# A change to a kernel

A Trainium2 kernel in raw Bass. Each change is traced through the code before it is run; then its result is given, and at the end why.

## The inputs

From the reference program:

~~~python
D_MODEL = 1024
BATCH = 1
SEQ = 512
DEPTH = 1
N_HEADS = 8
N_KV_GROUPS = 2
GROUP_SIZE = N_HEADS // N_KV_GROUPS
HEAD_DIM = 64
NSA_WIDTH = N_HEADS * HEAD_DIM
KV_WIDTH = N_KV_GROUPS * HEAD_DIM
CMP_STRIDE = 16
CMP_BLOCK = 2 * CMP_STRIDE
CMP_HIDDEN = 256
SEL_BLOCK = 64
SEL_PER_CMP = SEL_BLOCK // CMP_STRIDE
N_SELECT = 16
WINDOW = 512
Q_BLOCK = 128
LRU_WIDTH = 512
LRU_BLOCKS = 8
LRU_BLOCK_DIM = LRU_WIDTH // LRU_BLOCKS
CONV_WIDTH = 4
LRU_C = 8.0
N_BUCKETS = 32
MAX_DISTANCE = 128
N_BRANCHES = 2
EPS = 1e-6
NEG = -1e30
FORCE_SCORE = 1e9
IN_SIZES = (NSA_WIDTH, 6 * KV_WIDTH, NSA_WIDTH, 3 * N_HEADS, LRU_WIDTH, LRU_WIDTH, N_BRANCHES * D_MODEL)
D_IN = NSA_WIDTH + 6 * KV_WIDTH + NSA_WIDTH + 3 * N_HEADS + LRU_WIDTH + LRU_WIDTH + N_BRANCHES * D_MODEL
M_HEADS = 4
M_HEAD_DIM = 128
M_WIDTH = M_HEADS * M_HEAD_DIM
CHUNK = 64
D_HEADS = 4
D_HEAD_DIM = 64
D_V_DIM = 2 * D_HEAD_DIM
D_WIDTH = D_HEADS * D_V_DIM
ROPE_THETA = 500000.0
ROPE_DIM = D_HEAD_DIM // 4
def setup_inputs(seed=0):
    out = dict(first_inputs(seed))
    for name, value in second_inputs(seed + 1).items():
        if name != "x":
            out[name + "_2"] = value
    return out
def setup_inputs(seed=0):
    import zlib
    import numpy as np
    out = dict(_drawn_inputs(seed))
    spreads = {}
    factors = {'q_norm_gain': 7.312,
     'k_norm_gain': 5.484,
     'cmp_b1': 7.085,
     'lru_ba': 8.0,
     'lru_bx': 8.0,
     'norm1_w_2': 6.824,
     'b_igate_2': 64.0,
     'conv_b_2': 57.942,
     'mlstm_norm_w_2': 5.03,
     'q_norm_w_2': 8.0,
     'k_norm_w_2': 8.0,
     'lam_q1_2': 64.0,
     'lam_k1_2': 64.0,
     'lam_q2_2': 8.0,
     'lam_k2_2': 8.0,
     'subln_w_2': 4.897,
     'norm2_w_2': 2.866,
     'b_rg_2': 6.79,
     'b_re_2': 5.318}
    for name, (base, spread) in spreads.items():
        noise = np.random.default_rng([zlib.crc32(name.encode()), seed]).standard_normal(out[name].shape)
        drawn = base * np.exp(spread * noise) if base else spread * noise
        out[name] = __import__('jax').numpy.asarray(drawn.astype(out[name].dtype))
    for name, factor in factors.items():
        out[name] = (out[name] * factor).astype(out[name].dtype)
    return out
~~~

## The kernel

This version passes the check below. Parts that the changes do not touch are left out, as marked.

~~~python
import numpy as np
import concourse.bass as bass
from concourse import mybir
F32 = mybir.dt.float32
I32 = mybir.dt.int32
U32 = mybir.dt.uint32
ALU = mybir.AluOpType
ACT = mybir.ActivationFunctionType
AX = mybir.AxisListType
S, D = 512, 1024
NT = 4
NEG = -1e30
# ... lines 13 to 19 left out
def constants():
# ... lines 21 to 23 left out
    parts["ident"] = (p == f)
# ... lines 25 to 60 left out
    def __init__(self, sem, step=1):
        self.sem, self.step, self.n, self.values = sem, step, 0, {}
    def up(self, *name):
        self.n += self.step
        self.values[name] = self.n
        return self.sem, self.step
    def at(self, *name):
        return self.sem, self.values.get(name, 0)
# ... lines 69 to 91 left out
    def wait_ge(self, sem, value):
        if self.seen.get(str(sem), 0) < value:
            self.e.wait_ge(sem, value)
            self.seen[str(sem)] = value
# ... lines 96 to 110 left out
def build(nc, A, out, CD, COFF, CSMALL):
    counts = []
    def sig(*names, step=1):
        made = [Count(nc.alloc_semaphore(n), step) for n in names]
        counts.extend(made)
        return made if len(made) > 1 else made[0]
    def sbuf(name, n):
        return nc.alloc_sbuf_tensor(name, [128, n], F32).ap()
    K = sbuf("K", CSMALL)
# ... lines 120 to 127 left out
    AN = sbuf("AN", AR)
# ... lines 129 to 137 left out
    def k(name):
        o, n = COFF[name]
        return K[:, o:o + n]
    xs = X.rearrange("p (i d) -> p i d", i=NT)
    hT = HT.rearrange("p (c t) -> p c t", c=8)
    ident, ones = k("ident"), k("ones")
# ... lines 144 to 215 left out
    MISC = AN[:, 21984:22552]
# ... lines 217 to 224 left out
    LM, LINE = AN[:, 18944:20992], AN[:, 8704:10752]
    flip, flips = MISC[:, 0:128], MISC[:, 128:256]
# ... lines 227 to 237 left out
    ACC = [MISC[:, 0:256], MISC[:, 256:512]]
# ... lines 239 to 241 left out
    xn2 = AN[:, 0:4096].rearrange("p (i d) -> p i d", i=NT)
    o = 0
    QM = area(2048).rearrange("p (c t) -> p c t", c=4)
    KM = area(2048).rearrange("p (c t) -> p c t", c=4)
    VA = area(4 * 516).rearrange("p (i h d) -> p i h d", i=4, h=4)
    OM = area(2048).rearrange("p (i d) -> p i d", i=4)
    QDR = area(2048).rearrange("p (i d) -> p i d", i=4)
    KDR = area(2048).rearrange("p (i d) -> p i d", i=4)
    VD = area(2048).rearrange("p (i d) -> p i d", i=4)
    QKDo = o
    QDT = area(2048).rearrange("p (c t) -> p c t", c=4)
    KDT = area(2048).rearrange("p (c t) -> p c t", c=4)
    PB2 = [area(512) for _ in range(4)]
    PT2 = [area(512) for _ in range(2)]
    CV = [area(516) for _ in range(2)]
    IG, LF, MR, CUM = (AN[0:4, QKDo + 512 * n:QKDo + 512 * (n + 1)] for n in range(4))
    MT2 = AN[:, QKDo:QKDo + 4096].rearrange("p (i c t) -> p c i t", i=4, c=8)
    TA, TB_ = PB2[0][0:4, :], PB2[1][0:4, :]
    ONE4 = PB2[2][0:4, :]
    EM = ONE4
    RA = [PB2[3], PT2[0], PT2[1], CV[0]]
    CI = CV[1][0:4, 0:512]
    SQ2 = VD.rearrange("p i d -> p (i d)")
    RT = [AN[:, QKDo + 2048 + 256 * n:QKDo + 2048 + 256 * (n + 1)].rearrange("p (i h f) -> p i h f", i=4, h=8)
          for n in range(4)]
    omf = OM.rearrange("p i d -> p (i d)")
    CB = [omf[:, 0:1030], WIQ[:, 3072:4102]]
    HM, HD = QDR, KDR
    kdr = KDR.rearrange("p i d -> p (i d)")
    WB = [kdr[:, 1280:1792], PB2[0]]
    SB = [kdr[:, 0:1280], omf[:, 0:1280]]
    SB2 = [CV[0][:, 0:512], CV[1][:, 0:512]]
    HMT, HDT = QM, KM
    half_t = [hT[:, 4 * a:4 * a + 4, 256 * b:256 * b + 256] for a in range(2) for b in range(2)]
    TS = [X[:, 1024 * n:1024 * n + 1024].rearrange("p (c t) -> p c t", c=4) for n in range(4)]
    WH = [[W[s][:, 1024 * x:1024 * x + 1024].rearrange("p (c f) -> p c f", c=4) for x in range(3)] for s in range(2)]
    WS = [[AN[:, QKDo + 5120 + 1536 * n + 512 * x:QKDo + 5632 + 1536 * n + 512 * x].rearrange("p (c f) -> p c f", c=4)
           for x in range(3)] for n in range(2)]
    WS0 = [[a[:, x, :].rearrange("p (c f) -> p c f", c=4) for x in range(3)] for a in (KM, QM)]
    P1C, U2, U3, U4 = ([SQ2[:, 1024 * n + 256 * x:1024 * n + 256 * x + 256] for n in range(2)] for x in range(4))
    offs = [0, 512, 896, 1152]
    msc = 128.0 ** -0.5
    o = 0
    smn[0] = mark
    XN = area(4096).rearrange("p (i d) -> p i d", i=4)
    XG = [XN[:, i, :] for i in range(4)]
    YO = [area(1024), GBC[:, 0:1024]]
    WR = area(8 * 36).rearrange("p (c n) -> p c n", c=8)
    LG = area(4 * 36).rearrange("p (i n) -> p i n", i=4)
    O1, O2 = (area(128).rearrange("p (i n) -> p i n", i=4) for _ in range(2))
    WRS = area(8 * 36).rearrange("p (c n) -> p c n", c=8)
    RBS = area(36)
    assert o <= 6160
    XGT = [HT[:, 1024 * n:1024 * n + 1024].rearrange("p (c t) -> p c t", c=8) for n in range(2)]
    AG = [HT[:, 2048 + 256 * n:2304 + 256 * n] for n in range(2)]
    AA = [HT[:, 2560 + 256 * n:2816 + 256 * n] for n in range(2)]
    AT = [HT[:, 3072 + 256 * n:3328 + 256 * n].rearrange("p (c t) -> p c t", c=2) for n in range(2)]
    XT3 = [HT[:, 0:2048].rearrange("p (i c t) -> p i c t", i=4, c=4),
           HT[:, 2048:3072].rearrange("p (i c t) -> p i c t", i=2, c=4)]
    R4, EL, TQ, EM2 = (YO[0][:, 32 * n:32 * n + 32] for n in range(4))
    PRE = [YO[0][:, 128 + 32 * n:160 + 32 * n] for n in range(NT)]
    TM = HT[:, 1152:1280].rearrange("p (i n) -> p i n", i=4)
    CH, CW = ([HT[:, a + 128 * n:a + 128 * n + 128].rearrange("p (i n) -> p i n", i=4) for n in range(2)] for a in (3072, 3328))
    RH = HT[:, 3584:4096].rearrange("p (n i r) -> p n i r", n=2, i=4)
    WE = [AN[:, a:a + 4096] for a in (6160, 10256, 18448)] + W[0:3] + [AN[:, 14352:18448], X, W[3]]
    NE = len(WE)
    outr = out.rearrange("a s d -> (a s) d")
    assert mark + 700 < 2700
    RB = small(36)
    LX = small(16).rearrange("p (i n) -> p i n", i=4)
    SS2, BS = small(8), small(4)
    G1, G2, G3, E1, E2, PGT = (small(4) for _ in range(6))
    CNT = small(32)
    RNK = small(8)
    MODP = small(16).rearrange("p (k c) -> p k c", k=2)
    TID, WPL = small(32).bitcast(U32), small(32)
    W0, W1 = small(4), small(4)
    EID, EF, XT, XE, TC, BASE = small(16), small(16), small(32), small(32), small(32), small(32)
    eidi = EID.bitcast(I32)
    FLAG = small(1)
    flagi = small(1).bitcast(I32)
    COL, ROW, WHOLE, NONE_ = (small(8) for _ in range(4))
    x_in = sig(*[f"x{i}_in" for i in range(NT)], step=16)
    consts_in, gain_in, line_in, rows_in, w2c_in, small_in, bd_in, bars_in, wr_in = sig(
        "consts_in", "gain_in", "line_in", "rows_in", "w2c_in", "small_in", "bd_in", "bars_in", "wr_in", step=16)
    line_out, line_back, xn_out = sig("line_out", "line_back", "xn_out", step=16)
    x_spilled = sig(*[f"x{i}_spilled" for i in range(NT)], step=16)
    x_back = sig(*[f"x{i}_back" for i in range(NT)], step=16)
    x_out = sig("x_half0_out", "x_half1_out", step=16)
    ring = sig(*[f"ring{i}_in" for i in range(4)], step=16)
    last_in = sig("last_chunks0_in", "last_chunks4_in", step=16)
    exp_in = sig(*[f"expert{i}_in" for i in range(NE)], step=16)
    mod_out, mod_back = sig("mod_out", "mod_back", step=16)
    part_in = sig("ada_half0_in", "ada_half1_in", step=16)
    b1_in = sig("b1_in", step=16)
    stage_in = sig(*[f"stage{i}_in" for i in range(4)], step=16)
    xg_in = sig(*[f"xg{i}_in" for i in range(4)], step=16)
    yo_out = sig(*[f"yo{i}_out" for i in range(2)], step=16)
    ones_set, norm_act, norm_dve = sig("ones_set", "norm_act", "norm_dve")
    hn_act, hn_dve, conv_dve, cmp_act, cmp_dve = sig("hn_act", "hn_dve", "conv_dve", "cmp_act", "cmp_dve")
    spl_act, spl_dve, rope_act, rope_dve = sig("spl_act", "spl_dve", "rope_act", "rope_dve")
    lru_act, lru_dve, gate_act = sig("lru_act", "lru_dve", "gate_act")
    sel_act, sel_dve = sig("sel_act", "sel_dve")
    max_dve = sig("max_dve")
    ada_dve, mod_dve = sig("ada_dve", "mod_dve")
    sg_act, mt_dve = sig("sigmoid_act", "mt_dve")
    res_dve, on_act, on_dve = sig("res_dve", "on_act", "on_dve")
    if_act, if_dve = sig("if_act", "if_dve")
    rot_act, rot_dve = sig("rot_act", "rot_dve")
    qk_dve, qk_act, set_dve = sig("qk_dve", "qk_act", "set_dve")
    set_act = sig("set_act")
    mw_dve, mw_act, den_act, den_dve, hm_act = sig("mw_dve", "mw_act", "den_act", "den_dve", "hm_act")
    dmax_dve, dexp_act, diff_dve, hd_act = sig("dmax_dve", "dexp_act", "diff_dve", "hd_act")
    om_act, om_dve = sig("om_act", "om_dve")
    rt_act, rt_dve = sig("rt_act", "rt_dve")
    moe_act, more_dve = sig("moe_act", "more_dve")
# ... lines 358 to 371 stand in the diff
                ("conv_w", A["conv_w"].rearrange("j (r c) -> (j r) c", c=128), 16),
                ("conv_b", r128(A["conv_b"]), 4), ("lru_ba", r128(A["lru_ba"]), 4),
                ("lru_bx", r128(A["lru_bx"]), 4), ("lam", r128(A["lru_lambda"]), 4),
                ("b1", A["cmp_b1"].rearrange("k (r c) -> (k r) c", c=128), 4),
                ("pe", A["cmp_pe"].rearrange("k (j u) d -> (k j) (u d)", u=2), 32)):
            pool.dma_start(ROWA[n:n + cnt, :], src).then_inc(*rows_in.up())
            n += cnt
        for src, cnt in ((A["q_norm_gain"].rearrange("(a d) -> a d", a=1), 1), (A["k_norm_gain"], 3)):
            for half in range(2):
                pool.dma_start(ROWA[n:n + cnt, 64 * half:64 * half + 64], src).then_inc(*rows_in.up())
            n += cnt
        pool.dma_start(ROWA[n:n + 8, :], A["c_2"].rearrange("a (r c) -> (a r) c", c=128)).then_inc(*rows_in.up())
        n = 0
        for src, cnt in (
                (A["norm1_w_2"].rearrange("a (r c) -> (a r) c", c=128), 8),
                (A["norm2_w_2"].rearrange("a (r c) -> (a r) c", c=128), 8),
                (A["conv_w_2"].rearrange("a j (r c) -> (a j r) c", c=128), 32),
                (A["conv_b_2"].rearrange("a (r c) -> (a r) c", c=128), 8),
                (A["subln_w_2"], 1), (A["mlstm_norm_w_2"][0], 4),
                (A["b_ada_2"].rearrange("a (r c) -> (a r) c", c=128), 48)):
            pool.dma_start(ROWB[n:n + cnt, :], src).then_inc(*rows_in.up())
            n += cnt
        for kk in range(2):
            pool.dma_start(w2c[:, kk], A["cmp_w2"][kk].rearrange("(c p) d -> p c d", p=128)).then_inc(*w2c_in.up())
        pool.dma_start(POSI.bitcast(I32), A["positions_2"].rearrange("a (i p) -> p (a i)", p=128),
                       allow_slow_non_contiguous=True).then_inc(*small_in.up())
        for n, nm in enumerate(("q_norm_w_2", "k_norm_w_2")):
            pool.dma_start(QKW[:, 64 * n:64 * n + 64],
                           bass.AP(A[nm].tensor, A[nm].offset, [[0, 128], [1, 64]])).then_inc(*small_in.up())
        for n, nm in enumerate(("lam_q1_2", "lam_k1_2", "lam_q2_2", "lam_k2_2")):
            pool.dma_start(LQ[0:1, 64 * n:64 * n + 64], A[nm]).then_inc(*small_in.up())
        for n, nm in enumerate(("b_igate_2", "b_fgate_2")):
            pool.dma_start(BIF[0:4, n:n + 1], A[nm].rearrange("a h -> h a"),
                           allow_slow_non_contiguous=True).then_inc(*small_in.up())
    def pe_norm(pe, wp):
        u = B.take(0, 8, "gain")
        wp.wait_ge(*gain_in.at())
        wp.wait_ge(*consts_in.at("ident"))
        pe.transpose(u.ap[:, 0:8], NG[0:8, :], ident[0:8, 0:8]).then_inc(*u.filled)
        for i in range(NT):
            for q in range(2):
                u = B.take(0, 8, "xT", i, q)
                wp.wait_ge(*u.free)
                wp.wait_ge(*norm_dve.at("xn", i))
                for c4 in range(4):
                    t = pe.transpose(u.ap[:, tile(c4)], xn1[:, i, tile(4 * q + c4)], ident)
                t.then_inc(*u.filled)
    def act_norm(act, wa):
        def turned(i):
            u = B.use("xT", i, 1)
            wa.wait_ge(*B.use("gain").out)
            wa.wait_ge(*u.full)
            for c4 in range(4):
                t = act.activation(hT[:, 4 + c4, tile(i)], u.ap[:, tile(c4)], ACT.Identity, scale=NGC[:, 4 + c4:5 + c4])
            t.then_inc(*u.read)
        for i in range(NT):
            wa.wait_ge(*x_in[i].at())
            act.activation(xn1[:, i, :], xs[:, i, :], ACT.Square, accum_out=SS[:, i:i + 1]).then_inc(*norm_act.up("sum", i))
# ... lines 430 to 437 stand in the diff
    def dve_norm(dve, wd):
        dve.memset(REL[32:33, :], 1.0).then_inc(*ones_set.up())
        u = B.use("gain")
        wd.wait_ge(*u.full)
        dve.tensor_copy(NGC, u.ap[:, 0:8]).then_inc(*u.read)
        def turned(i):
            u = B.use("xT", i, 0)
            wd.wait_ge(*B.use("gain").out)
            wd.wait_ge(*u.full)
            dve.tensor_tensor(hT[:, 0:4, tile(i)], u.ap.rearrange("p (c t) -> p c t", c=4), fv(NGC[:, 0:1], [[1, 4], [0, 128]]),
                              ALU.mult).then_inc(*u.read)
        for i in range(NT):
            wd.wait_ge(*norm_act.at("root", i))
            dve.reciprocal(RS[:, i:i + 1], RS[:, i:i + 1]).then_inc(*norm_dve.up("rs", i))
            wd.wait_ge(*norm_dve.at("rs", i))
            dve.tensor_scalar(xn1[:, i, :], xs[:, i, :], RS[:, i:i + 1], None, ALU.mult).then_inc(*norm_dve.up("xn", i))
            if i:
                turned(i - 1)
        turned(3)
    def wait_hT(w, i):
        w.wait_ge(*B.use("xT", i, 0).out)
        w.wait_ge(*B.use("xT", i, 1).out)
    def pe_line(pe, wp):
        for j in range(4):
            u = B.take(0, 8, "line", j)
            wp.wait_ge(*u.free)
            wp.wait_ge(*line_in.at())
            wp.wait_ge(*ones_set.at())
            wp.wait_ge(*consts_in.at())
            pe.matmul(u.ap[0:8, :], REL[0:33, :], LM[0:33, j * 512:(j + 1) * 512], start=True, stop=True).then_inc(*u.filled)
    def dve_line(dve, wd):
        for j in range(4):
            u = B.use("line", j)
            wd.wait_ge(*u.full)
            dve.tensor_copy(LINE[0:8, j * 512:(j + 1) * 512], u.ap[0:8, :]).then_inc(*u.read)
    def pool_line(pool, wg):
        for j in range(4):
            wg.wait_ge(*B.use("line", j).out)
        pool.dma_start(scr.rearrange("h a n -> h (a n)"), LINE[0:8, :]).then_inc(*line_out.up())
        wg.wait_ge(*line_out.at())
        pool.dma_start(REV.rearrange("p (h k) -> p h k", h=8),
                       bass.AP(scr.tensor, 1024 + 256, [[1, 128], [2048, 8], [1, 256]])).then_inc(*line_back.up())
        for r in range(4):
            pool.dma_start(BCT[31 * r:31 * r + 31],
                           bass.AP(scr.tensor, 2048 * r, [[16, 31], [4 * 2048, 2], [1, 512]])).then_inc(*line_back.up())
    def pe_bias(pe, wp):
        for j in range(4):
            u = B.take(0, 8, "b2", j)
            wp.wait_ge(*u.free)
            wp.wait_ge(*line_back.at())
            pe.matmul(u.ap, flip, REV[:, j * 512:(j + 1) * 512], start=True, stop=True).then_inc(*u.filled)
        for i in range(NT):
            u = B.take(0, 8, "bc", i)
            wp.wait_ge(*u.free)
            for g in range(2):
                t = pe.matmul(u.ap[:, g * 124:(g + 1) * 124], BCT[0:124, g, tile(i)], flips[0:124, 0:124], start=True, stop=True)
            t.then_inc(*u.filled)
    def pe_cols(pe, wp):
        u = B.take(0, 8, "cols")
        wp.wait_ge(*u.free)
        wp.wait_ge(*rows_in.at())
        pe.transpose(u.ap[:, 0:nA], ROWA[0:nA, :], ident[0:nA, 0:nA])
        pe.transpose(u.ap[:, 128:128 + nB], ROWB[0:nB, :], ident[0:nB, 0:nB]).then_inc(*u.filled)
    def act_bias(act, wa):
        wa.wait_ge(*consts_in.at())
        for j in range(4):
            u = B.use("b2", j)
            wa.wait_ge(*u.full)
            act.activation(B2[:, 2 * j:2 * j + 2, :].rearrange("p h k -> p (h k)"), u.ap, ACT.Copy, scale=-1.0).then_inc(*u.read)
        for i in range(NT):
            u = B.use("bc", i)
            wa.wait_ge(*u.full)
            act.activation(BC[:, i].rearrange("p h c -> p (h c)"), u.ap[:, 0:248], ACT.Copy).then_inc(*u.read)
    def dve_cols(dve, wd):
        wd.wait_ge(*consts_in.at())
        u = B.use("cols")
        wd.wait_ge(*u.full)
        dve.tensor_copy(COLA[:, 0:nA], u.ap[:, 0:nA])
        dve.tensor_copy(COLB[:, 0:nB], u.ap[:, 128:128 + nB]).then_inc(*u.read)
    def sp_kvq(sp, ws):
        sp.dma_start(wv(0, 8, 512), wsrc(w1in, 512, 512)).then_inc(*ring[0].up("kv"))
        sp.dma_start(wv(3, 8, 280)[:, :, 0:256], wsrc(w1in, 1024, 256)).then_inc(*ring[3].up("kw"))
        sp.dma_start(wv(3, 8, 280)[:, :, 256:280], wsrc(w1in, 1792, 24)).then_inc(*ring[3].up("kw"))
        sp.dma_start(wv(1, 8, 512), wsrc(w1in, 0, 512)).then_inc(*ring[1].up("q"))
        sp.dma_start(wv(2, 8, 512), wsrc(w1in, 1816, 512)).then_inc(*ring[2].up("u"))
    def pe_tokens(pe, wp, name, slot, nw, tiles=range(NT)):
        for i in tiles:
            u = B.take(0, 8, name, i)
            wp.wait_ge(*u.free)
            wp.wait_ge(*ring[slot].at(name))
            wait_hT(wp, i)
            for c in range(8):
                t = pe.matmul(u.ap[:, 0:nw], hT[:, c, tile(i)], wv(slot, 8, nw)[:, c, :], start=c == 0, stop=c == 7)
            t.then_inc(*u.filled)
    def act_kv(act, wa):
        for i in range(NT):
            u = B.use("kv", i)
            wa.wait_ge(*u.full)
            act.activation(KVD[:, i], fv(u.ap, [[64, 4], [0, 2], [1, 64]]), ACT.Copy)
            wa.wait_ge(*B.use("xT", 3, 0).out)
            act.activation(KV[:, i, 0:256], u.ap[:, 256:512], ACT.Copy).then_inc(*u.read)
    def act_q(act, wa):
        for i in range(NT):
            u = B.use("q", i)
            wa.wait_ge(*u.full)
            wa.wait_ge(*B.use("bc", 3).full)
            act.activation(QR[:, i, :].rearrange("p (r g d) -> p g r d", r=4, g=2),
                           u.ap.rearrange("p (g r d) -> p g r d", g=2, r=4), ACT.Copy).then_inc(*u.read)
    def act_kw(act, wa, tiles):
        for i in tiles:
            u = B.use("kw", i)
            wa.wait_ge(*u.full)
            act.activation(KV[:, i, 256:512], u.ap[:, 0:256], ACT.Copy)
            act.activation(SG[:, i, :], u.ap[:, 256:280], ACT.Copy).then_inc(*u.read)
    def act_headnorm(act, wa):
        wa.wait_ge(*B.use("q", 3).out)
        wa.wait_ge(*line_back.at())
        act.activation(SQ, QR.rearrange("p i d -> p (i d)"), ACT.Square).then_inc(*hn_act.up("q"))
        wa.wait_ge(*B.use("kw", 3).out)
        wa.wait_ge(*B.use("cols").out)
        for j, o0 in enumerate((0, 256)):
            act.activation(GBC[:, 512 * j:512 * j + 512].rearrange("p (i d) -> p i d", i=4), KV[:, :, o0:o0 + 128],
                           ACT.Square).then_inc(*hn_act.up("k", j))
        wa.wait_ge(*hn_dve.at("sum", 1))
        act.activation(HR, HS, ACT.Sqrt, bias=eps, scale=1.0 / 64).then_inc(*hn_act.up("root"))
    def dve_headnorm(dve, wd):
        wd.wait_ge(*hn_act.at("q"))
        dve.tensor_reduce(HS[:, 0:32], SQ.rearrange("p (n d) -> p n d", d=64), AX.X, ALU.add)
        for j in range(2):
            wd.wait_ge(*hn_act.at("k", j))
            dve.tensor_reduce(HS[:, 32 + 8 * j:40 + 8 * j], GBC[:, 512 * j:512 * j + 512].rearrange("p (n d) -> p n d", d=64),
                              AX.X, ALU.add).then_inc(*hn_dve.up("sum", j))
        wd.wait_ge(*hn_act.at("root"))
        dve.reciprocal(HR, HR).then_inc(*hn_dve.up("r"))
        wd.wait_ge(*hn_dve.at("r"))
        qv = QR.rearrange("p i (h d) -> p (i h) d", d=64)
        dve.tensor_tensor(qv, qv, fv(HR[:, 0:32], [[1, 32], [0, 64]]), ALU.mult).then_inc(*hn_dve.up("q"))
        for j, o0 in enumerate((0, 256)):
            v = KV[:, :, o0:o0 + 128].rearrange("p i (g d) -> p i g d", g=2)
            for g in range(2):
                rv = fv(HR[:, 32 + 8 * j + g:33 + 8 * j + g], [[2, 4], [0, 64]])
                dve.tensor_tensor(v[:, :, g, :], v[:, :, g, :], rv, ALU.mult).then_inc(*hn_dve.up("k", j, g))
        dve.tensor_scalar(QG, ca["qg"], -0.125, None, ALU.mult).then_inc(*hn_dve.up("qg"))
    def pool_bd(pool, wg):
        wg.wait_ge(*conv_dve.at("bd0"))
        for n, wn in enumerate(("lru_wa", "lru_wx")):
            v = A[wn].rearrange("(m q) d e -> q d m e", q=2)
            for q in range(2):
                pool.dma_start(BD[64 * q:64 * q + 64, n, :, 64 * q:64 * q + 64], v[q]).then_inc(*bd_in.up())
    def pe_u(pe, wp, ms):
        for m in ms:
            u = B.take(0, 8, "u", m)
            wp.wait_ge(*u.free)
            wp.wait_ge(*ring[2].at("u"))
            for c in range(8):
                t = pe.matmul(u.ap, wv(2, 8, 512)[:, c, tile(m)], hT[:, c, :], start=c == 0, stop=c == 7)
            t.then_inc(*u.filled)
    def act_u(act, wa, ms):
# ... lines 596 to 619 left out
    def pe_blocks(pe, wp):
        for kk in range(2):
            for g in range(2):
# ... lines 623 to 625 left out
                for i in range(NT):
                    t = pe.transpose(u.ap[:, tile(i)], KVD[:, i, 2 * kk + g].rearrange("p u d -> p (u d)"), ident)
                t.then_inc(*u.filled)
    def pe_turns(pe, wp):
        for r in range(4):
# ... lines 631 to 633 left out
            for i in range(NT):
                t = pe.transpose(u.ap[:, tile(i)], QR[:, i, tile(r)], ident)
            t.then_inc(*u.filled)
        for j, o0 in enumerate((0, 256)):
# ... lines 638 to 640 left out
            for i in range(NT):
                t = pe.transpose(u.ap[:, tile(i)], KV[:, i, o0:o0 + 128], ident)
# ... lines 643 to 690 left out
    def pe_turn_hidden(pe, wp):
# ... lines 692 to 694 left out
        for hc in range(2):
            t = pe.transpose(u.ap[:, tile(hc)], HIDT[:, tile(hc)], ident)
        t.then_inc(*u.filled)
    def pe_cmp(pe, wp):
        for kk in range(2):
            u = B.take(0, 8, "cmp", kk)
            wp.wait_ge(*u.free)
            wp.wait_ge(*w2c_in.at())
# ... lines 703 to 734 left out
    def pe_gates(pe, wp):
# ... lines 736 to 738 left out
        pe.transpose(u.ap[:, 0:31], KCN[0:31, :], ident[0:31, 0:31]).then_inc(*u.filled)
        for m in range(4):
            for n in range(2):
# ... lines 742 to 744 left out
                wp.wait_ge(*bd_in.at())
# ... lines 746 to 774 left out
    def dve_scalars(dve, wd):
# ... lines 776 to 794 left out
        wd.wait_ge(*small_in.at())
# ... lines 796 to 844 left out
    def pe_compressed(pe, wp, i, x):
# ... lines 846 to 857 left out
        elif 2 < ph < 5:
# ... lines 859 to 861 left out
            for h4 in range(4):
                t = pe.transpose(u.ap[0:31, tile(h4)], scv[:, 4 * (ph - 3) + h4, :], ident)
# ... lines 864 to 884 left out
    def pe_ada(pe, wp, p):
# ... lines 886 to 890 left out
        if kind in (2, 5):
            p0 = 32 * (kind // 3)
            wp.wait_ge(*bars_in.at())
# ... lines 894 to 901 left out
    def pe_attention(pe, wp):
        for step in range(STEPS):
# ... lines 904 to 924 left out
            if 0 <= step - 4 < NU:
# ... lines 926 to 929 left out
                for j in range(i + 1):
                    t = pe.transpose(u.ap[:, tile(j)], PU[(step - 4) % 5][:, tile(j)], ident)
# ... lines 932 to 940 left out
    av_pe, sc_dve, sc_pool = sig("values_pe", "scale_dve", "scale_pool")
# ... lines 942 to 1050 left out
        for step in range(STEPS):
# ... lines 1052 to 1077 left out
        for step in range(NU + 2):
# ... lines 1079 to 1127 left out
        for step in range(STEPS):
# ... lines 1129 to 1211 left out
        for step in range(3, 32):
# ... lines 1213 to 1244 left out
    def act_merge1(act, wa):
        for n, kind in enumerate((2, 5)):
            wa.wait_ge(*B.use("pT", NU - 1).full)
            wa.wait_ge(*av_pe.at(28))
            act.dma_start(BAR[32 * n:32 * n + 1, :], A["b_ada_2"][:, kind * 1024:(kind + 1) * 1024]).then_inc(*bars_in.up())
        for step in range(32):
# ... lines 1251 to 1264 left out
        for step in range(32):
# ... lines 1266 to 1300 left out
    def pe_turn_x(pe, wp, name, xn, i):
        for q in range(2):
# ... lines 1303 to 1305 left out
            for c4 in range(4):
                t = pe.transpose(u.ap[:, tile(c4)], xn[:, i, tile(4 * q + c4)], ident)
# ... lines 1308 to 1386 left out
    win2_pool, win2_dve = sig("halves_pool", "halves_dve")
# ... lines 1388 to 1490 left out
    def pe_tokens2(pe, wp, name, slot, i, lo=0, hi=8):
# ... lines 1492 to 1518 left out
    def pe_block2(pe, wp):
# ... lines 1520 to 1523 left out
        for n, name in enumerate(("i", "f")):
# ... lines 1525 to 1527 left out
            for i in range(NT):
                t = pe.transpose(u.ap[0:4, tile(i)], IFT[:, i, 4 * n:4 * n + 4], ident)
# ... lines 1530 to 1539 left out
        for j in range(4):
            pe.transpose(u.ap[:, 4 * j:4 * j + 4], CI[:, tile(j)], ident[0:4, 0:4])
            t = pe.transpose(u.ap[:, 16 + 4 * j:20 + 4 * j], EM[:, tile(j)], ident[0:4, 0:4])
        t.then_inc(*u.filled)
        for n, src in enumerate((QDR, KDR)):
            for h in range(4):
# ... lines 1546 to 1548 left out
                for i in range(NT):
                    t = pe.transpose(u.ap[:, tile(i)], src[:, i, tile(h)], ident)
# ... lines 1551 to 1555 left out
    def act_block2(act, wa):
# ... lines 1557 to 1564 left out
        wa.wait_ge(*small_in.at())
# ... lines 1566 to 1697 left out
    def pe_mlstm(pe, wp):
        for h in range(5):
            if h < 4:
                for j in range(4):
# ... lines 1702 to 1704 left out
                    pe.matmul(u.ap[:, 0:n], fv(ident[0:4, h:h + 1], [[0, 128]]), RA[j][0:4, 128 * j:512],
# ... lines 1706 to 1788 left out
    def pe_turn_h(pe, wp, name, src, i, ready):
# ... lines 1790 to 1792 left out
        for c in range(4):
            t = pe.transpose(u.ap[:, tile(c)], src[:, i, tile(c)], ident)
# ... lines 1795 to 1826 left out
    dav_pe = sig("dvalues_pe")
# ... lines 1828 to 1831 left out
    def pe_diff(pe, wp):
        for step in range(ND + 3):
# ... lines 1834 to 1845 left out
            if 0 <= step - 2 < ND:
# ... lines 1847 to 1850 left out
                for j in range(i + 1):
                    t = pe.transpose(u.ap[:, tile(j)], PB2[(step - 2) % 4][:, tile(j)], ident)
# ... lines 1853 to 1863 left out
        for step in range(ND + 3):
# ... lines 1865 to 1907 left out
        for step in range(ND + 3):
# ... lines 1909 to 1967 left out
    win_act, win_dve, win_pool = sig("win_act", "win_dve", "win_pool")
# ... lines 1969 to 2135 left out
    def act_wr(act, wa):
        wa.wait_ge(*B.use("mv", 3, 3).full)
        wa.wait_ge(*hd_act.at(3, 3))
        act.dma_start(WR[:, :, 0:4], A["w_rg_2"][0].rearrange("(c p) n -> p c n", p=128)).then_inc(*wr_in.up())
        act.dma_start(WR[:, :, 4:36], A["w_re_2"][0].rearrange("(c p) n -> p c n", p=128)).then_inc(*wr_in.up())
        act.dma_start(RB[:, 0:4], bass.AP(A["b_rg_2"].tensor, A["b_rg_2"].offset, [[0, 128], [1, 4]])).then_inc(*wr_in.up())
        act.dma_start(RB[:, 4:36], bass.AP(A["b_re_2"].tensor, A["b_re_2"].offset, [[0, 128], [1, 32]])).then_inc(*wr_in.up())
    def pe_router_bias(pe, wp):
        u = B.take(6, 7, "lgb")
        wp.wait_ge(*u.free)
        wp.wait_ge(*wr_in.at())
# ... lines 2147 to 2150 left out
    def dve_router_bias(dve, wd):
        wd.wait_ge(*wr_in.at())
# ... lines 2153 to 2166 left out
    def pe_turn_x3(pe, wp, i, q):
# ... lines 2168 to 2170 left out
        for c4 in range(4):
            t = pe.transpose(u.ap[:, tile(c4)], xs[:, i, tile(4 * q + c4)], ident)
# ... lines 2173 to 2183 left out
    pre_pool = sig("pre_pool")
# ... lines 2185 to 2391 left out
    more_pe = sig("more_pe")
# ... lines 2393 to 2432 left out
    def sp_expert(sp, ws, m, halves=(0, 1)):
# ... lines 2434 to 2514 left out
    def pe_turn_in(pe, wp, e):
        for q in range(2):
# ... lines 2517 to 2519 left out
            for c4 in range(4):
                t = pe.transpose(u.ap[:, tile(c4)], fv(XG[e % 4][:, 4 * q + c4:4 * q + c4 + 1], [[8, 128]]), ident)
            t.then_inc(*u.filled)
    def pe_turn_act(pe, wp, e):
# ... lines 2524 to 2526 left out
        for c in range(2):
            t = pe.transpose(u.ap[:, tile(c)], fv(AA[e % 2][:, c:c + 1], [[2, 128]]), ident)
# ... lines 2529 to 2730 left out
        wp = Waits(pe)
# ... lines 2732 to 2765 left out
        wa = Waits(act)
# ... lines 2767 to 2799 left out
        wd = Waits(dve)
# ... lines 2801 to 2847 left out
def program(nc, shapes):
# ... lines 2849 to 2853 left out
    CD = nc.dram_tensor("in_constants", table.shape, F32, kind="ExternalInput").ap()
    out = nc.dram_tensor("out_0", (1, S, D), F32, kind="ExternalOutput").ap()
    build(nc, A, out, CD, off, n)
# ... lines 2857 to 2869 left out
~~~

## The check

Each version is built for the chip and then run in the instruction-level simulator with its race detector on. The run must end, and the outputs must be finite and agree with the reference within bounds. A version can fail by a data race, a semaphore race, a deadlock, NaN or inf, wrong values, a read of memory that it has not written, or a refusal by the build. The simulator fills memory that was never written with NaN and refuses most reads of bytes that still belong to an earlier tile.

## Change 1, to the kernel above

~~~diff
--- before.py
+++ after.py
@@ -358,14 +358,13 @@
     def sp_x(sp, ws):
         for i in range(NT):
             sp.dma_start(xs[:, i, :], A["x"][0, tile(i), :]).then_inc(*x_in[i].up())
+        sp.dma_start(LM[0:33, :], CD[0:33, CSMALL:CSMALL + 2048]).then_inc(*line_in.up())
+        sp.dma_start(MISC[:, 0:256], CD[:, CSMALL + 2048:CSMALL + 2304]).then_inc(*line_in.up())
+        sp.dma_start(K[:, 129:CSMALL], CD[:, 129:CSMALL]).then_inc(*consts_in.up())
     def act_loads(act, wa):
         act.dma_start(K[:, 0:129], CD[:, 0:129]).then_inc(*consts_in.up("ident"))
         act.dma_start(NG[0:8, :], r128(A["norm_gain"])).then_inc(*gain_in.up())
         act.dma_start(REL[0:32, :], A["rel_bias"]).then_inc(*line_in.up())
-    def act_more_loads(act, wa):
-        act.dma_start(LM[0:33, :], CD[0:33, CSMALL:CSMALL + 2048]).then_inc(*line_in.up())
-        act.dma_start(MISC[:, 0:256], CD[:, CSMALL + 2048:CSMALL + 2304]).then_inc(*line_in.up())
-        act.dma_start(K[:, 129:CSMALL], CD[:, 129:CSMALL]).then_inc(*consts_in.up())
     def pool_loads(pool, wg):
         n = 0
         for name, src, cnt in (
@@ -430,8 +429,6 @@
             wa.wait_ge(*norm_act.at("sum", i))
             wa.wait_ge(*consts_in.at("ident"))
             act.activation(RS[:, i:i + 1], SS[:, i:i + 1], ACT.Sqrt, bias=eps, scale=1.0 / D).then_inc(*norm_act.up("root", i))
-            if i == 1:
-                act_more_loads(act, wa)
             if i:
                 turned(i - 1)
         turned(3)
~~~

### Trace

1. The diff, in order.
   - Hunk 1 moves three loads from `act_more_loads` on the ACT queue to the end of `sp_x` on the SP queue. They are `LM[0:33, :]` and `MISC[:, 0:256]`, each adding 16 to `line_in`, and `K[:, 129:CSMALL]`, adding 16 to `consts_in`.
   - `act_loads` is unchanged: `K[:, 0:129]` under "ident", NG, and REL.
   - Hunk 2 removes the call at `i == 1` in `act_norm`. Shapes and byte ranges stay the same.

2. Are the moved operands legal? Each is a plain same-dtype copy from DRAM to SBUF, and SP may issue those. LM is AN columns 18944 to 20991. MISC starts at 21984, so its first 256 columns end at 22239. They do not overlap. `K[:, 129:]` and `K[:, 0:129]` are disjoint too. These destinations raise no data conflict among themselves.

3. Which waits left with the removed call? On ACT, the old call stood after `wa.wait_ge(*consts_in.at("ident"))`, first met at i = 0. So the second `consts_in` increment was issued only after the first load had reached its full 16. The sequence was 0 to 16 for ident, then 16 to 32 for the rest. The SP copy has no wait: four x loads are issued, then these three. ACT issues the ident load independently.

4. `line_in`: do the waits still name everything? There is one REL load on ACT and two loads on SP, all under the empty name. The total is 48 in any tracing order, so the last recorded value for `at()` is 48. `pe_line` waits for that value before reading REL and LM. Three increments of 16 are all needed to reach 48, and none can stand in for another. `pe_bias` reads flip later, behind `line_back`, which follows the line chain. This semaphore closes.

5. `consts_in`: what numbers do the names get? `up` does `self.n += self.step` and stores the result. If ACT is traced before SP, "ident" is 16 and the empty name is 32. If SP is traced first, the empty name is 16 and "ident" is 32. The calls that fix the order are left out.

6. ACT traced first. `pe_norm` waits for 16, then reads `ident[0:8, 0:8]`; `act_norm` waits for 16, then uses `bias=eps`. Two DMAs on two queues now add to one semaphore with no order between them. The SP load of columns 129 onward can supply the 16 while columns 0 to 128 are still in flight, and partial increments of both can mix. The Trainium skill's DMA page says that two DMAs in flight sharing a semaphore can pass a wait before the intended one has landed, and that completion is not FIFO per issuing engine. Nothing else on PE covers the whole ident load: `gain_in` counts a different transfer on the same queue, of only eight partitions. The x loads being issued earlier on SP do not order ACT's ident load either.

7. SP traced first. The ident waits ask for 32 and need both loads, so PE and ACT are covered. Their later `consts_in.at()` of 16 is dropped by the `self.seen` test. `dve_cols` asks for 16, which either DMA could supply. If `dve_norm` precedes it, DVE has already waited on `norm_act.at("root", i)`, which ACT raised after its own wait for 32. That chain would make the ambiguous wait harmless, but the call order is left out.

8. Can the SP loads deadlock or hit stale bytes? They carry no wait, so no cycle forms. LM and MISC are now written earlier than before, at the start of SP's work. The first readers shown are `pe_line` and `pe_bias`, both behind the 48. `act_norm` and `dve_norm` write xn1 and hT; the definition of xn1 is left out, so its range cannot be checked against LM.

9. Weighing. The removal takes away the only wait that separated two increments of `consts_in`. The numbering keeps names that assume ident completes first. Under ACT-first numbering the fault is met at the earliest `consts_in` wait, on PE or ACT. Under SP-first numbering the remaining wait for 16 may be ordered by other chains, which leaves a real chance of passing. The more direct forecast is a wait for 16 that different increments can meet; stale reads of ident or eps would be a consequence.

Verdict before the run: it fails with a semaphore race (chance of passing: 35 in 100).

### Result

The version failed with a semaphore race.

~~~text
SemaphoreRace: Activation (I-4291) waits for semaphore $120 consts_in >= 16, which can be met by Activation (I-4284) (incremented it to 16) and also by SP (I-9476) (incremented it to 32): on hardware the wait may pass after either.
~~~

## Trying a fix

Step 6 found this fault. The message's wait for `consts_in >= 16` is Activation I-4291; I-4284 is the ident load, and SP I-9476 is the moved `K[:, 129:CSMALL]` load. The repair must order SP's increment after ident's; one SP wait does so for every waiter.

~~~diff
--- before.py
+++ after.py
@@ -361,4 +361,5 @@
         sp.dma_start(LM[0:33, :], CD[0:33, CSMALL:CSMALL + 2048]).then_inc(*line_in.up())
         sp.dma_start(MISC[:, 0:256], CD[:, CSMALL + 2048:CSMALL + 2304]).then_inc(*line_in.up())
+        ws.wait_ge(*consts_in.at("ident"))
         sp.dma_start(K[:, 129:CSMALL], CD[:, 129:CSMALL]).then_inc(*consts_in.up())
     def act_loads(act, wa):
~~~

The message's ident wait on Activation asks for 16, so SP waits for the full 16 of ident before its increment can start. Any wait for 16 then counts ident alone. ACT issues ident without a wait, so no cycle should form. The three loads stay on SP, and `line_in` still needs all 48. The remaining risks are a left-out reader affected by the earlier LM or MISC writes, and the lookup of "ident" when SP is traced; both look small. Chance of passing: 90 in 100.

The patched version passed the check.

The run confirms that one SP wait clears the race; the patched version was not run on a chip. It cures the fault: SP cannot issue the second increment before ident's full count. The three loads stay on SP. Given up is the overlap of the two K loads, and whatever SP issues behind the wait is held too. A semaphore of its own for the K load would avoid that, if every wait that needs both K loads then waits on both semaphores; so the order that the text before the patch says the repair must make is one cure, not the only one. The forecast's small risks were guesses at left-out lines.

## Why change 1 failed

The rule that decides the case is on the Trainium skill's DMA page: two DMAs in flight on one semaphore can pass a wait before the intended one has landed. In the first kernel the second load was issued from `act_more_loads`, called at `i == 1` behind the ident wait on the same queue.

On a chip, harm is possible: ACT could take `eps`, or PE `ident`, early (not run); where `eps` lies within K is not printed.

The trace in hindsight. The forecast was right. Steps 3 and 6 decided it. The result settles the open numbering of step 5: "ident" is 16, so the SP-first case of step 7 did not arise; step 7 followed a conditional branch resting on left-out call order. Step 4 clears `line_in`: three increments, one full count of 48; the patched version leaves that semaphore so. Step 9 is inexact where it says that the removal takes away the wait: the wait stays in `act_norm`, and only the load left its place after it.

To carry over. When a DMA moves to another queue but keeps a semaphore that has waits for intermediate counts, check whether its old place, after such a wait, was what kept its increment from meeting that wait.
